# A change to a kernel

A Trainium2 kernel in Tile for eight cores. Each change is traced through the code before it is run; then its result is given, and at the end why.

## The inputs

From the reference program:

~~~python
D_MODEL = 2048
BATCH = 1
SEQ = 128
DEPTH = 2
DEC_BATCH = 1
DEC_SEQ = 256
PAST_LEN = 128
GRID_W = 64
EXPAND = 2
E_MIX = EXPAND * D_MODEL
E_A = E_MIX // 2
E_B = E_MIX - E_A
HEAD_DIM = 128
N_HEADS_A = E_A // HEAD_DIM
NA_ROWS = 8
NA_COLS = 16
NA_QB = 16
NA_KS = NA_QB + NA_COLS
SHORT_CONV = 3
E_C = E_MIX
CONF_CONV = 31
N_EVEN = (DEPTH + 1) // 2
N_ODD = DEPTH // 2
ALPHA = (2.0 * DEPTH) ** 0.25
BETA = (8.0 * DEPTH) ** -0.25
LN_EPS = 1e-5
NEG_BIG = -1e30
kernel_name = "hybrid_natten_shortconv_conformer_dit_step"
_drawn_inputs = setup_float32
def setup_float32(seed: int = 0) -> dict:
    key = jax.random.key(0)
    ks = jax.random.split(key, 24)
    f32 = jnp.float32
    nrm = lambda k, s: jax.random.normal(k, s, f32)
    return {
        "x_prompt": nrm(ks[0], (BATCH, SEQ, D_MODEL)),
        "x_sample": nrm(ks[1], (DEC_BATCH, DEC_SEQ, D_MODEL)),
        "cache_k": nrm(ks[2], (DEC_BATCH, N_EVEN, PAST_LEN, N_HEADS_A, HEAD_DIM)),
        "cache_v": nrm(ks[3], (DEC_BATCH, N_EVEN, PAST_LEN, N_HEADS_A, HEAD_DIM)),
        "c": nrm(ks[4], (DEC_BATCH, D_MODEL)),
        "c_ctx": nrm(ks[5], (D_MODEL,)),
        "w_ada": nrm(ks[6], (DEPTH, D_MODEL, 3 * D_MODEL)) * D_MODEL ** -0.5,
        "b_ada": nrm(ks[7], (DEPTH, 3 * D_MODEL)) * 0.01,
        "ln_g": 1.0 + 0.01 * nrm(ks[8], (DEPTH, D_MODEL)),
        "ln_b": 0.01 * nrm(ks[9], (DEPTH, D_MODEL)),
        "w_in_even": nrm(ks[10], (N_EVEN, D_MODEL, 4 * E_A + 4 * E_B)) * D_MODEL ** -0.5,
        "conv_short_w": nrm(ks[11], (N_EVEN, SHORT_CONV, E_B)) * SHORT_CONV ** -0.5,
        "rpb": 0.02 * nrm(ks[12], (N_EVEN, N_HEADS_A, 2 * NA_ROWS - 1, 2 * NA_COLS - 1)),
        "w_out_even": nrm(ks[13], (N_EVEN, E_MIX, D_MODEL)) * (E_MIX ** -0.5) * BETA,
        "w_in_odd": nrm(ks[14], (N_ODD, D_MODEL, 3 * E_C)) * D_MODEL ** -0.5,
        "conv_conf_w": nrm(ks[15], (N_ODD, CONF_CONV, E_C)) * CONF_CONV ** -0.5,
        "conv_conf_b": 0.01 * nrm(ks[16], (N_ODD, E_C)),
        "ln_conf_g": 1.0 + 0.01 * nrm(ks[17], (N_ODD, E_C)),
        "ln_conf_b": 0.01 * nrm(ks[18], (N_ODD, E_C)),
        "w_out_odd": nrm(ks[19], (N_ODD, E_C, D_MODEL)) * (E_C ** -0.5) * BETA,
    }
def setup_float32(seed=0):
    import zlib
    import numpy as np
    out = dict(_drawn_inputs(seed))
    spreads = {}
    factors = {'cache_k': 4.48,
     'cache_v': 4.059,
     'b_ada': 5.251,
     'ln_g': 12.908,
     'ln_b': 12.911,
     'rpb': 200.0,
     'conv_conf_b': 23.292,
     'ln_conf_g': 200.0,
     'ln_conf_b': 200.0}
    for name, (base, spread) in spreads.items():
        noise = np.random.default_rng([zlib.crc32(name.encode()), seed]).standard_normal(out[name].shape)
        drawn = base * np.exp(spread * noise) if base else spread * noise
        out[name] = __import__('jax').numpy.asarray(drawn.astype(out[name].dtype))
    for name, factor in factors.items():
        out[name] = (out[name] * factor).astype(out[name].dtype)
    return out
def setup_inputs():
    return {k: jnp.asarray(v).astype(jnp.bfloat16) for k, v in setup_float32(0).items()}
~~~

## The kernel

This version passes the check below. Parts that the changes do not touch are left out, as marked.

~~~python
import numpy as np
import concourse.bass as bass
from concourse import mybir
BF = mybir.dt.bfloat16
F32 = mybir.dt.float32
ALU = mybir.AluOpType
ACT = mybir.ActivationFunctionType
AX = mybir.AxisListType
GROUPS = [list(range(8))]
CORES = ("core_a", "core_b", "hbm")
ALPHA = 4.0 ** 0.25
EPS = 1e-5
NEG = -1e30
WARM = 6
def input_shard_spec():
    return {
        "cache_k": (None, None, None, CORES, None),
        "cache_v": (None, None, None, CORES, None),
        "rpb": (None, CORES, None, None),
        "conv_short_w": (None, None, CORES),
        "conv_conf_w": (None, None, CORES),
        "conv_conf_b": (None, CORES),
        "ln_conf_g": (None, CORES),
        "ln_conf_b": (None, CORES),
        "w_out_odd": (None, CORES, None),
    }
def _const_bf():
    ident = np.eye(128, dtype=np.float32)
    sel = np.zeros((128, 2, 32), np.float32)
    for i in range(2):
        for r in range(8):
            for p in range(16):
                sel[r * 16 + p, i, i * 16 + p] = 1.0
    rev = np.zeros((128, 128), np.float32)
    for l in range(2):
        for j in range(64):
            rev[l * 64 + j, l * 64 + 63 - j] = 1.0
    mask = np.zeros((128, 64), np.float32)
    for j in range(64):
        cq = 63 - j
        s = min(max(cq - 8, 0), 48)
        for ck in range(64):
            if not (s <= ck < s + 16):
                mask[j, ck] = NEG
    mask[64:] = mask[:64]
    ones = np.full((128, 1), 1.0 / 4096, np.float32)
    pick = np.zeros((128, 8), np.float32)
    for q in range(4):
        for st in range(2):
            pick[32 * q + st, 2 * q + st] = 1.0
    chan = np.kron(np.eye(32, dtype=np.float32), np.ones((4, 4), np.float32))
    back = np.zeros((128, 4, 32), np.float32)
    for c in range(32):
        for f in range(4):
            back[4 * c + 3 - f, f, c] = 1.0
    return np.concatenate(
        [ident, sel.reshape(128, 64), rev, mask, chan, back.reshape(128, 128), ones, pick], axis=1
    )
def _const_f32():
    avg = np.zeros((128, 128), np.float32)
    for a in range(128):
        for b in range(128):
            if a % 16 == b % 16:
                avg[a, b] = 1.0 / 2048
    return np.concatenate([avg, np.eye(128, dtype=np.float32)], axis=1)
def kernel(tc, ins, outs):
    nc = tc.nc
# ... lines 68 to 71 left out
    with ExitStack() as es:
        wp = es.enter_context(tc.tile_pool(name="w", bufs=6))
        w2 = es.enter_context(tc.tile_pool(name="w2", bufs=4))
        sb = es.enter_context(tc.tile_pool(name="sb", bufs=1))
        tp = es.enter_context(tc.tile_pool(name="tp", bufs=2))
        dr = es.enter_context(tc.tile_pool(name="dr", bufs=1, space=bass.MemoryType.DRAM))
        pm = es.enter_context(tc.tile_pool(name="pm", bufs=4, space=bass.MemoryType.PSUM))
        pa = es.enter_context(tc.tile_pool(name="pa", bufs=2, space=bass.MemoryType.PSUM))
        pt = es.enter_context(tc.tile_pool(name="pt", bufs=2, space=bass.MemoryType.PSUM))
        E_ = mybir.EngineType
        es.enter_context(tc.manual_schedule(engines={E_.PE, E_.SP, E_.Pool, E_.Activation, E_.DVE}))
        def psum_mm():
            return pm.tile([128, 512], F32, name="mm", tag="mm")
        def psum_aux():
            return pa.tile([128, 512], F32, name="aux", tag="aux")
        def psum_tr():
            return pt.tile([128, 1024], BF, name="tr", tag="tr")
        class Group:
            def __init__(self, dsts):
                self.cm = tc.collective(replica_groups=GROUPS, shared_outs=list(dsts), sems=len(dsts))
                self.cc = self.cm.__enter__()
                self.left = len(dsts)
                self.slots = list(zip(dsts, self.cc.sems))
            def reserve(self):
                return self.slots.pop(0)
            def send(self, src, slot=None, repeat=None, rearrange=None, sizes=None):
                dst, r = slot or self.reserve()
                n = self.cc.remote_dma_broadcast_einops(
                    dst, src, remote_sem=r, repeat=repeat, rearrange=rearrange, sizes=sizes
                )
                self.cc.wait_inc(r, n, acquire=[dst])
                self.left -= 1
                if not self.left:
                    self.cm.__exit__(None, None, None)
        grp = {}
        def dap(src, pattern, off=0):
            return bass.AP(src.tensor, src.offset + off, pattern)
        x_in = {"S": ins["x_sample"], "P": ins["x_prompt"]}
        TT = {"S": 256, "P": 128}
        CH = (("S", 0), ("S", 1), ("P", 0))
        crow = sb.tile([32, 128], BF, name="crow")
        nc.scalar.dma_start(out=crow[0:16, :], in_=ins["c"][:, :].rearrange("o (k p) -> (o k) p", p=128))
        nc.scalar.dma_start(out=crow[16:32, :], in_=ins["c_ctx"][:].rearrange("(k p) -> k p", p=128))
        cb = sb.tile([128, 649], BF, name="cb")
# ... lines 116 to 126 left out
        def load_half(t, src2d, start, h):
            nc.sync.dma_start(
                out=t[:, 8 * h : 8 * h + 8, :],
                in_=src2d[h * 1024 : h * 1024 + 1024, bass.ds(start, 256)].rearrange("(k p) c -> p k c", p=128),
            )
        def load_cols(t, src2d, start):
            nc.sync.dma_start(
                out=t[:], in_=src2d[:, bass.ds(start, 256)].rearrange("(k p) c -> p k c", p=128)
            )
        def wtile():
            return wp.tile([128, 16, 256], BF, name="w", tag="w")
        def w2tile():
            t = w2.tile([128, 4608], BF, name="w2", tag="w2")
            return t[:, 0:4096].rearrange("p (k c) -> p k c", k=16)
# ... lines 141 to 146 left out
        brow = sb.tile([12, 128], BF, name="brow")
# ... lines 148 to 150 left out
        for st, mt in (("P", 1), ("S", 2)):
            t = sb.tile([128, mt, 256], BF, name=f"xcol{st}")
            nc.sync.dma_start(out=t[:], in_=x_in[st][0, :, own].rearrange("(m p) c -> p m c", p=128))
            xcol[st] = t
        wseg = {"q": wtile(), "k": wtile()}
        load_cols(wseg["q"], we, pid * 256)
        mhalf = sb.tile([128, 4], F32, name="mhalf")
        nc.gpsimd.memset(mhalf[:], -0.5)
        epsr = sb.tile([128, 2], F32, name="epsr")
        nc.gpsimd.memset(epsr[:, 0:1], 0.0)
        nc.gpsimd.memset(epsr[:, 1:2], EPS)
        crow31 = sb.tile([124, 128], BF, name="crow31")
# ... lines 163 to 165 left out
        bconf = sb.tile([4, 128], BF, name="bconf")
        nc.gpsimd.dma_start(out=bconf[:], in_=ins["conv_conf_b"][0].rearrange("(j c) -> j c", j=4))
        hT = {}
        for st in ("P", "S"):
            hT[st] = sb.tile([128, TT[st] // 128, 8, 256], BF, name=f"hT{st}", tag=f"hT{st}")
        shg = sb.tile([128, 8, 4], F32, name="shg")
        grp["h"] = Group([hT["P"][:, 0], hT["S"][:, 0], hT["S"][:, 1], shg[:]])
        wpad = sb.tile([128, 4, 40], BF, name="wpad")
        nc.gpsimd.memset(wpad[:], 0.0)
        sel4 = sb.tile([128, 4, 4, 32, 4], BF, name="sel4")
# ... lines 176 to 179 left out
        for st in ("S", "P"):
            ups[st] = sb.tile([128, 2, TT[st] + 2], BF, name=f"up{st}")
            for e in (0, TT[st] + 1):
                nc.gpsimd.memset(ups[st][:, :, e : e + 1], 0.0)
        sc = sb.tile([128, 16, 32], BF, name="sc")
# ... lines 185 to 187 left out
        cT = sb.tile([128, 32], F32, name="cT")
        nc.vector.tensor_copy(cT[:], tps[:, 0:32])
        cth = sb.tile([128, 32], F32, name="cth")
        nc.scalar.activation(cth[:], cT[:], ACT.Tanh, scale=0.5)
        cs2 = sb.tile([128, 32], F32, name="cs2")
# ... lines 193 to 200 left out
        def ada_mm(l, q, ps, col, halves=(0, 1), js=(0, 1)):
            w = ada[l, q]
            for j in js:
                for kt in range(16):
                    nc.tensor.matmul(
                        ps[:, col + 2 * j : col + 2 * j + 2],
                        w[:, kt, j * 128 : j * 128 + 128],
                        sc[:, kt, 0:2],
                        start=kt == 0,
                        stop=kt == 15,
                    )
        def ada_out(l, q, ps, col, name, plus=0.0):
            t = sb.tile([128, 2, 2], F32, name=name)
            nc.vector.scalar_tensor_tensor(
                t[:],
                ps[:, col : col + 4].rearrange("p (j s) -> p j s", j=2),
                plus,
                bT[:, :, 3 * l + q : 3 * l + q + 1].broadcast_to([128, 2, 2]),
                ALU.add,
                ALU.add,
            )
            return t
        tps = psum_tr()
        nc.tensor.transpose(tps[:, 0:4], bconf[:], ident[0:4, 0:4])
        pTb = sb.tile([128, 4], BF, name="pTb")
        nc.vector.tensor_copy(pTb[:], tps[:, 0:4])
        nc.tensor.transpose(tps[:, 4:128], crow31[:], ident[0:124, 0:124])
        nc.vector.tensor_scalar(
            wpad[:, :, 4:35], tps[:, 4:128].rearrange("p (t k) -> p t k", t=4), 0.5, None, ALU.mult
        )
        wexp = sb.tile([128, 16, 36], BF, name="wexp")
        bph = sb.tile([128, 16], F32, name="bph")
        def spread4(i, f):
            return sel4[:, i, f].rearrange("p c f -> p (c f)")
        def conv_params(hf):
            ps = psum_aux()
            for n in range(8):
                g = 8 * hf + n
                for f in range(4):
                    nc.tensor.matmul(
                        ps[:, n * 36 : n * 36 + 36],
                        spread4(g % 4, f),
                        wpad[:, g // 4, f : f + 36],
                        start=f == 0,
                        stop=f == 3,
                    )
            if hf:
                for i in range(4):
                    for f in range(4):
                        nc.tensor.matmul(
                            ps[:, 288 + 4 * i : 292 + 4 * i], spread4(i, f), pTb[:], start=f == 0, stop=f == 3
                        )
                nc.vector.tensor_copy(
                    bph[:].rearrange("p (t i) -> p i t", t=4), ps[:, 288:304].rearrange("p (i t) -> p i t", i=4)
                )
            nc.vector.tensor_copy(
                wexp[:, 8 * hf : 8 * hf + 8, :], ps[:, 0:288].rearrange("p (g k) -> p g k", g=8)
            )
        def pe_warm(n):
            ps = psum_mm()
            for _ in range(n):
                nc.tensor.matmul(
                    ps[:], ident, sel4[:, 0].rearrange("p f c g -> p (f c g)"), start=True, stop=True
                )
        conv_params(0)
        xT = {}
        xTt = psum_tr()
        def x_trans(st):
            mt = TT[st] // 128
            xT[st] = xTt[:, 0:256] if st == "P" else xTt[:, 256:768]
            for m in range(mt):
                for j in range(2):
                    nc.tensor.transpose(
                        xT[st][:, (m * 2 + j) * 128 : (m * 2 + j) * 128 + 128],
                        xcol[st][:, m, j * 128 : j * 128 + 128],
                        ident,
                    )
        psA = psum_aux()
        ada_mm(0, 1, psA, 0)
        tps = psum_tr()
        nc.tensor.transpose(tps[:, 0:12], brow[:], ident[0:12, 0:12])
        bT = sb.tile([128, 2, 6], F32, name="bT")
        nc.vector.tensor_copy(bT[:].rearrange("p j q -> p (j q)"), tps[:, 0:12])
        x_trans("P")
        scale0 = ada_out(0, 1, psA, 0, "scale0", 1.0)
        x_trans("S")
        hloc = {}
        for st, ci in (("P", 1), ("S", 0)):
            mt = TT[st] // 128
            loc = sb.tile([128, mt, 2, 128], BF, name=f"hloc{st}")
            hloc[st] = loc
            for j in range(2):
                xv = xT[st][:, 0 : 256 * mt].rearrange("p (m j t) -> p m j t", m=mt, j=2)[:, :, j, :]
                if st == "P":
                    nc.vector.tensor_scalar(loc[:, :, j, :], xv, scale0[:, j, ci : ci + 1], None, ALU.mult)
                else:
                    nc.scalar.activation(loc[:, :, j, :], xv, ACT.Copy, scale=scale0[:, j, ci : ci + 1])
        conv_params(1)
        pe_warm(WARM)
        for st, m in (("P", 0), ("S", 0), ("S", 1)):
            grp["h"].send(hloc[st][:, m].rearrange("p j t -> p (j t)"), repeat="R p f -> S p R f")
        nc.gpsimd.memset(wseg["k"][0:1, 0, 0:1], 0.0)
        prow = sb.tile([14, 128], BF, name="prow")
        nc.gpsimd.dma_start(
            out=prow[0:6, :], in_=ins["conv_short_w"][0].rearrange("k (j c) -> j k c", j=2)
        )
        for n, k in enumerate(("ln_conf_g", "ln_conf_b")):
            nc.gpsimd.dma_start(
                out=prow[6 + 4 * n : 10 + 4 * n, :], in_=ins[k][0].rearrange("(j c) -> j c", j=4)
            )
        load_cols(wseg["k"], we, pid * 256 + 2048)
        ada[0, 0] = w2tile()
        load_cols(ada[0, 0], w_ada[0], pid * 256)
        wseg["v"] = wtile()
        load_cols(wseg["v"], we, pid * 256 + 2 * 2048)
        def load_seg(name, n):
            wseg[name] = wtile()
            load_cols(wseg[name], we, pid * 256 + n * 2048)
        def load_ada(l, q):
            ada[l, q] = w2tile()
            load_cols(ada[l, q], w_ada[l], pid * 256 + q * 2048)
        kc = sb.tile([128, 256], BF, name="kc")
        vc = sb.tile([128, 256], BF, name="vc")
        rpbT = sb.tile([128, 2, 7, 64], BF, name="rpbT")
        cf = sb.tile([128, 256], F32, name="cf")
        avg = cf[:, 0:128]
        xres = sb.tile([128, 3, 256], BF, name="xres")
        gb_t = sb.tile([128, 4, 256], BF, name="gb_t")
        def late_loads():
            load_cols(wseg["ga"], we, pid * 256 + 3 * 2048)
            nc.sync.dma_start(out=cb[:, 128:649], in_=cb_d[:, 128:649])
            nc.sync.dma_start(out=kc[:], in_=ins["cache_k"][0, 0].rearrange("l h d -> l (h d)"))
            nc.sync.dma_start(out=vc[:], in_=ins["cache_v"][0, 0].rearrange("l h d -> l (h d)"))
            rp = ins["rpb"]
            for h in range(2):
                src = rp[0, h]
                for l in range(2):
                    nc.sync.dma_start(
                        out=rpbT[64 * l : 64 * l + 64, h, :, :],
                        in_=bass.AP(
                            src.tensor, h * 465 + (4 - l) * 31 + 15 - 63, [[1, 64], [31, 7], [1, 64]]
                        ),
                    )
            nc.sync.dma_start(out=cf[:], in_=cf_d[:, :])
            load_ada(0, 2)
            load_ada(1, 0)
            load_seg("cg", 5)
            load_ada(1, 1)
            load_ada(1, 2)
            load_seg("xin", 6)
            load_seg("gb", 7)
            load_seg("bg", 4)
            for n, (st, m) in enumerate(CH):
                nc.sync.dma_start(
                    out=xres[:, n, :],
                    in_=x_in[st][0, bass.ds(pid * 16 + m * 128, 16), :].rearrange("p (b c) -> b p c", b=8),
                )
            for n, k in enumerate(("ln_g", "ln_b")):
                for l in range(2):
                    src = ins[k][l, :]
                    nc.sync.dma_start(
                        out=gb_t[:, 2 * n + l, :], in_=dap(src, [[256, 8], [0, 16], [1, 256]])
                    )
        def params():
            tps = psum_tr()
            nc.tensor.transpose(tps[:, 0:14], prow[:], ident[0:14, 0:14])
            pT = sb.tile([128, 14], F32, name="pT")
            nc.vector.tensor_copy(pT[:], tps[:, 0:14])
            pT2 = sb.tile([128, 8], F32, name="pT2")
            nc.vector.tensor_scalar(pT2[:], tps[:, 6:14], 0.5, None, ALU.mult)
            for h in range(2):
                nc.vector.tensor_tensor(
                    rpbT[:, h, :, :],
                    rpbT[:, h, :, :],
                    maskc.unsqueeze(1).broadcast_to([128, 7, 64]),
                    ALU.add,
                )
            tps = psum_tr()
            for h in range(2):
                nc.tensor.transpose(tps[:, h * 128 : h * 128 + 128], kc[:, h * 128 : h * 128 + 128], ident)
            kcT = sb.tile([128, 2, 128], BF, name="kcT")
            nc.vector.tensor_copy(kcT[:].rearrange("p h l -> p (h l)"), tps[:, 0:256])
            pT4 = sb.tile([128, 8], F32, name="pT4")
            nc.vector.tensor_scalar(pT4[:], pT2[:], 0.5, None, ALU.mult)
            return pT, pT2, pT4, kcT
        def h0(st, kt):
            return hT[st][:, :, kt // 2, (kt % 2) * 128 : (kt % 2) * 128 + 128]
        def proj(st, w, hk, mid=None, at=15):
            T = TT[st]
            ps = psum_mm()
            for j in range(2):
                for kt in range(16):
                    nc.tensor.matmul(
                        ps[:, j * T : j * T + T],
                        w[:, kt, j * 128 : j * 128 + 128],
                        hk(st, kt),
                        start=kt == 0,
                        stop=kt == 15,
                    )
                    if isinstance(mid, dict):
                        if j * 16 + kt in mid:
                            mid[j * 16 + kt]()
                    elif j * 16 + kt == at and mid:
                        mid()
            return ps[:, 0 : 2 * T].rearrange("p (j t) -> p j t", j=2)
        def act(st, name, dt=BF, shape=None, tag=None):
            T = TT[st]
            return sb.tile(shape or [128, 2, T], dt, name=f"{name}{st}", tag=f"{tag or name}{st}")
        E = {"S": {}, "P": {}}
        def raw(st, name, mid=None, at=15):
            if st == "P" or mid:
                E[st][name] = proj(st, wseg[name], h0, mid, at)
                return
            ps = psum_mm()
            for m in range(2):
                for j in range(2):
                    for kt in range(16):
                        nc.tensor.matmul(
                            ps[:, j * 256 + m * 128 : j * 256 + m * 128 + 128],
                            wseg[name][:, kt, j * 128 : j * 128 + 128],
                            hT[st][:, m, kt // 2, (kt % 2) * 128 : (kt % 2) * 128 + 128],
                            start=kt == 0,
# ... lines 423 to 425 left out
        def shift_send():
            psA = psum_aux()
            ada_mm(0, 0, psA, 0)
            shift0 = ada_out(0, 0, psA, 0, "shift0")
            grp["h"].send(shift0[:].rearrange("p j s -> p (j s)"), repeat="R p f -> S p R f")
            wseg["ga"] = wtile()
            nc.gpsimd.memset(wseg["ga"][0:1, 0, 0:1], 0.0)
        def shift_apply():
            sh = shg[:].rearrange("p r (j s) -> p (r j) s", j=2)
            shb = sb.tile([128, 16, 2], BF, name="shb")
            nc.vector.tensor_copy(shb[:], sh)
            for st, n, split in (("P", 1, 10), ("S", 0, 11)):
                for kt in range(16):
                    h = h0(st, kt)
                    if kt < split:
                        nc.vector.tensor_scalar(h, h, sh[:, kt, n : n + 1], None, ALU.add)
                    else:
                        nc.scalar.activation(h, h, ACT.Identity, bias=sh[:, kt, n : n + 1])
            ps = psum_aux()
            for n, name in enumerate(("q", "k")):
                for j in range(2):
                    for kt in range(16):
                        nc.tensor.matmul(
                            ps[:, 4 * n + 2 * j : 4 * n + 2 * j + 2],
                            wseg[name][:, kt, j * 128 : j * 128 + 128],
                            shb[:, kt, :],
                            start=kt == 0,
                            stop=kt == 15,
                        )
            bias = sb.tile([128, 2, 2, 2], F32, name="qkb")
            nc.vector.tensor_scalar(
                bias[:, 0].rearrange("p j s -> p (j s)"), ps[:, 0:4], 128.0**-0.5, None, ALU.mult
            )
            nc.vector.tensor_copy(bias[:, 1].rearrange("p j s -> p (j s)"), ps[:, 4:8])
            for st, n in (("P", 1), ("S", 0)):
                q = act(st, "q")
                k = act(st, "k")
                for j in range(2):
                    nc.scalar.activation(
                        q[:, j, :], E[st]["q"][:, j, :], ACT.Identity, bias=bias[:, 0, j, n : n + 1], scale=128.0**-0.5
                    )
                    nc.vector.tensor_scalar(
                        k[:, j, :], E[st]["k"][:, j, :], bias[:, 1, j, n : n + 1], None, ALU.add
                    )
                E[st]["q"] = q
                E[st]["k"] = k
        def do_v(st):
            mt = TT[st] // 128
            ps = pt.tile([128, 512], F32, name="trf", tag="tr") if st == "S" else psum_aux()
            for m in range(mt):
                for kt in range(16):
                    nc.tensor.matmul(
                        ps[:, m * 256 : m * 256 + 256],
                        hT[st][:, m, kt // 2, (kt % 2) * 128 : (kt % 2) * 128 + 128],
                        wseg["v"][:, kt, :],
                        start=kt == 0,
                        stop=kt == 15,
                    )
            E[st]["v"] = act(st, "v", shape=[128, mt, 256])
            nc.scalar.activation(
                E[st]["v"][:].rearrange("p m c -> p (m c)"), ps[:, 0 : mt * 256], ACT.Copy
            )
        def do_ga(st):
            ps = proj(st, wseg["ga"], h0)
            th = act(st, "th", F32)
            nc.scalar.activation(th[:], ps, ACT.Tanh, scale=0.5)
            E[st]["ga"] = act(st, "ga")
            nc.vector.scalar_tensor_tensor(E[st]["ga"][:], th[:], 1.0, ps, ALU.add, ALU.mult)
            E[st]["o"] = act(st, "o", shape=[128, 4, TT[st]])
        def do_cg(st):
            ps = proj(st, wseg["cg"], h0)
            E[st]["cg"] = act(st, "cg")
            nc.scalar.activation(E[st]["cg"][:], ps, ACT.Copy)
        def do_xin(st, mid=None):
            T = TT[st]
            ps = proj(st, wseg["xin"], h0, mid)
            up = ups[st]
            nc.vector.tensor_tensor(up[:, :, 1 : T + 1], ps, E[st]["cg"][:], ALU.mult)
        def do_cv(st):
            T = TT[st]
            up = ups[st]
            cv = act(st, "cv", F32)
            for j in range(2):
                nc.vector.tensor_scalar(
                    cv[:, j, :], up[:, j, 0:T], pT[:, 3 * j : 3 * j + 1], None, ALU.mult
                )
                for k in (1, 2):
                    nc.vector.scalar_tensor_tensor(
                        cv[:, j, :],
                        up[:, j, k : k + T],
                        pT[:, 3 * j + k : 3 * j + k + 1],
                        cv[:, j, :],
                        ALU.mult,
                        ALU.add,
                    )
            E[st]["cv"] = cv
        def do_gb(st, mid=None, at=15):
            E[st]["gbp"] = proj(st, wseg["gb"], h0, mid, at)
        def do_gbe(st):
            ps = E[st]["gbp"]
            cv = E[st]["cv"]
            th = act(st, "th", F32)
            nc.scalar.activation(th[:], ps, ACT.Tanh, scale=0.5)
            sg = act(st, "sg", F32)
            nc.vector.scalar_tensor_tensor(sg[:], th[:], 1.0, ps, ALU.add, ALU.mult)
            nc.vector.scalar_tensor_tensor(cv[:], sg[:], 0.5, cv[:], ALU.mult, ALU.mult)
        def do_bg(st):
            ps = proj(st, wseg["bg"], h0)
            nc.vector.tensor_tensor(E[st]["o"][:, 2:4, :], ps, E[st]["cv"][:], ALU.mult)
        A = {}
        def att_scores(st, h):
            nk = 3 if st == "S" else 1
            K = nk * 128
            e = E[st]
            for m in range(TT[st] // 128):
                ps = psum_aux()
                qm = e["q"][:, h, m * 128 : m * 128 + 128]
                if st == "S":
                    nc.tensor.matmul(
                        ps[:, 0:256],
                        rev,
                        rpbT[:, h, 3 - 2 * m : 7 - 2 * m, :].rearrange("p a b -> p (a b)"),
                        start=True,
                        stop=False,
                    )
                    nc.tensor.matmul(ps[:, 0:256], qm, e["k"][:, h, :], start=False, stop=True)
                    nc.tensor.matmul(ps[:, 256:384], qm, kcT[:, h, :], start=True, stop=True)
                else:
                    nc.tensor.matmul(ps[:, 0:128], qm, e["k"][:, h, :], start=True, stop=True)
                mx = tp.tile([128, 1], F32, name="mx")
                nc.vector.tensor_reduce(mx[:], ps[:, 0:K], axis=AX.X, op=ALU.max, negate=True)
                pe = tp.tile([128, 384], BF, name="pe")
                sm = tp.tile([128, 1], F32, name="sm")
                nc.scalar.activation(pe[:, 0:K], ps[:, 0:K], ACT.Exp, bias=mx[:], accum_out=sm[:])
                A[st, h, m] = pe, sm
        def att_probs(st, h):
            K = 384 if st == "S" else 128
            for m in range(TT[st] // 128):
                pe, sm = A[st, h, m]
                rc = tp.tile([128, 1], F32, name="rc")
                nc.vector.reciprocal(rc[:], sm[:])
                pn = tp.tile([128, 384], BF, name="pn")
                nc.vector.tensor_scalar(pn[:, 0:K], pe[:, 0:K], rc[:], None, ALU.mult)
                A[st, h, m] = pn
        def att_trans(st, h):
            nk = 3 if st == "S" else 1
            K = nk * 128
            pT_ = act(st, f"pT{h}", shape=[128, nk, TT[st]])
            A[st, h] = pT_
            for m in range(TT[st] // 128):
                tps = psum_tr()
                for b in range(nk):
                    nc.tensor.transpose(
                        tps[:, b * 128 : b * 128 + 128], A[st, h, m][:, b * 128 : b * 128 + 128], ident
                    )
                nc.vector.tensor_copy(
                    pT_[:, :, m * 128 : m * 128 + 128],
                    tps[:, 0:K].rearrange("p (b q) -> p b q", b=nk),
                )
        def att_pv(st, h):
            T = TT[st]
            nk = 3 if st == "S" else 1
            e = E[st]
            po = psum_aux()
            for b in range(nk):
                if b < T // 128:
                    vv = e["v"][:, b, h * 128 : h * 128 + 128]
                else:
                    vv = vc[:, h * 128 : h * 128 + 128]
                nc.tensor.matmul(po[:, 0:T], vv, A[st, h][:, b, :], start=b == 0, stop=b == nk - 1)
            nc.vector.scalar_tensor_tensor(
                e["o"][:, h, :], po[:, 0:T], 0.5, e["ga"][:, h, :], ALU.mult, ALU.mult
            )
        def wo_view(tiles):
            v = [t[:].rearrange("p a b -> p (a b)").rearrange("p (k c) -> p k c", k=2) for t in tiles]
            return lambda kt, jc: v[kt // 2][:, kt % 2, jc * 512 : jc * 512 + 512]
        def out_proj(o, tok, wo, group, mid=None, evac=(0, 1, 0, 1)):
            part = tp.tile([128, 2048], BF, name="part")
            slot = group.reserve()
            for jc in range(4):
                ps = psum_mm()
                out_mm(ps[:], o, tok, wo, jc, range(4))
                out_evac(part[:, jc * 512 : jc * 512 + 512], ps[:], evac[jc])
                if jc == 1 and mid:
                    mid()
            group.send(part[:], slot, rearrange="R (S p) f -> S (R p) f")
            return slot[0]
        def out_mm(dst, o, tok, wo, jc, kts, cols=slice(0, 512)):
            for kt in kts:
                nc.tensor.matmul(
                    dst, o[:, kt, tok : tok + 128], wo(kt, jc)[:, cols], start=kt == 0, stop=kt == 3
                )
        def out_evac(dst, ps, eng):
            if eng:
                nc.scalar.activation(dst, ps, ACT.Copy)
            else:
                nc.vector.tensor_copy(dst, ps)
        def out_late(o, tok, wo, group, mid=None, mid2=None):
            part = tp.tile([128, 2048], BF, name="part")
            slot = group.reserve()
            ps = [psum_mm() for _ in range(4)]
            for jc in range(4):
                out_mm(ps[jc][:], o, tok, wo, jc, (0, 1))
            if mid:
                mid()
            for jc in range(4):
                out_mm(ps[jc][:], o, tok, wo, jc, (2, 3))
                out_evac(part[:, jc * 512 : jc * 512 + 512], ps[jc][:], jc % 2)
                if jc == 2 and mid2:
                    mid2()
            group.send(part[:], slot, rearrange="R (S p) f -> S (R p) f")
            return slot[0]
        def out_last(o, tok, wo, group):
            part = tp.tile([128, 2048], BF, name="part")
# ... lines 640 to 652 left out
        def ln_sum(recv, gate, res):
            ps = psum_aux()
            for jc in range(4):
                for i in range(2):
                    nc.tensor.matmul(
                        ps[32 * jc : 32 * jc + 32, 0:256],
                        sel[:, i, :],
                        recv[:, jc * 512 + i * 256 : jc * 512 + i * 256 + 256],
                        start=i == 0,
                        stop=i == 1,
                        tile_position=(0, 32 * jc),
                    )
            z = tp.tile([128, 256], F32, name="z")
            s = tp.tile([128, 2], F32, name="s")
            nc.vector.tensor_tensor(z[:], ps[:, 0:256], gate, ALU.mult)
            nc.vector.scalar_tensor_tensor(
                z[:], res, ALPHA, z[:], ALU.mult, ALU.add, accum_out=s[:, 0:1]
            )
            zq = tp.tile([128, 256], F32, name="zq")
            nc.scalar.activation(zq[:], z[:], ACT.Square, accum_out=s[:, 1:2])
            return z, s
        def ln_stat(z, s):
            pst = psum_aux()
            nc.tensor.matmul(pst[:, 0:2], avg, s[:], start=True, stop=True)
            t = tp.tile([128, 4], F32, name="t")
            nc.vector.tensor_tensor(t[:, 0:2], pst[:, 0:2], epsr[:], ALU.add)
            nc.vector.scalar_tensor_tensor(
                t[:, 2:3], t[:, 0:1], t[:, 0:1], t[:, 1:2], ALU.mult, ALU.subtract, reverse1=True
            )
            nc.gpsimd.tensor_tensor(t[:, 3:4], t[:, 2:3], mhalf[:, 0:1], ALU.pow)
            return t
        def ln_apply(out, z, t, g, b):
            tmp = tp.tile([128, 256], F32, name="tmp")
            nc.vector.scalar_tensor_tensor(tmp[:], z[:], t[:, 0:1], g, ALU.subtract, ALU.mult)
            nc.vector.scalar_tensor_tensor(out, tmp[:], t[:, 3:4], b, ALU.mult, ALU.add)
        vec = {}
        REST = ((0, 2), (1, 0), (1, 1), (1, 2))
        def ada_rest():
            ps = psum_mm()
            for kt in range(16):
                for n, lq in enumerate(REST):
                    nc.tensor.matmul(
                        ps[32 * n : 32 * n + 32, 0:256],
                        sc[:, kt, :],
                        ada[lq][:, kt, :],
                        start=kt == 0,
                        stop=kt == 15,
                        tile_position=(0, 32 * n),
                    )
                for j in range(2 if kt == 0 else 0):
                    for n, (l, q) in enumerate(REST):
                        r = 6 * j + 3 * l + q
                        nc.tensor.matmul(
                            ps[32 * n : 32 * n + 32, j * 128 : j * 128 + 128],
                            ident[0:12, r : r + 1].broadcast_to([12, 32]),
                            brow[:],
                            start=False,
                            stop=False,
                            tile_position=(0, 32 * n),
                        )
            vr = sb.tile([128, 256], BF, name="vr")
            nc.vector.tensor_copy(vr[:], ps[:, 0:256])
            return vr
        def vec_gather(vr):
            ps = psum_aux()
            nc.tensor.matmul(ps[0:8, 0:256], pick, vr[:], start=True, stop=True)
            vrow = sb.tile([8, 256], BF, name="vrow")
            nc.vector.tensor_copy(vrow[:], ps[0:8, 0:256])
            vd = dr.tile([8, 8, 256], BF, name="vd")
            grp["v"] = Group([vd[:], kvf[:]])
            grp["v"].send(vrow[:], repeat="R r c -> S R r c")
            grp["v"].send(kv[:].rearrange("p a b -> p (a b)"), repeat="R p f -> S p R f")
            vt = sb.tile([128, 4, 2, 256], BF, name="vt")
            for n, st in enumerate(("S", "P")):
                for q, name in enumerate(("gate0", "B", "A", "gate1")):
                    vec[name, st] = vt[:, q, n, :]
            return vt, vd[0, 0]
        def vec_affine(st):
            tmp = tp.tile([128, 256], F32, name="tmp")
            nc.vector.scalar_tensor_tensor(tmp[:], vec["A", st], 1.0, gb_t[:, 2, :], ALU.add, ALU.mult)
            nc.vector.tensor_tensor(vec["B", st], tmp[:], vec["B", st], ALU.add)
            nc.vector.scalar_tensor_tensor(vec["A", st], vec["A", st], 1.0, gb_t[:, 0, :], ALU.add, ALU.mult)
        y1 = sb.tile([128, 3, 256], F32, name="y1")
        hT1 = {}
        hbs = {}
        def b_mod(n, z, t):
            st, m = CH[n]
            hbs[n] = tp.tile([128, 256], BF, name="hb")
            ln_apply(hbs[n][:], z, t, vec["A", st], vec["B", st])
        def b_send(n):
            st, m = CH[n]
            hb = hbs[n]
            tps = psum_tr()
            for i in range(2):
                nc.tensor.transpose(
                    tps[:, i * 128 : i * 128 + 128], hb[:, i * 128 : i * 128 + 128], ident
                )
            loc = tp.tile([128, 256], BF, name="hl1")
            nc.scalar.activation(loc[:], tps[:, 0:256], ACT.Copy)
            grp["b" + st].send(loc[:], repeat="R p f -> S p R f")
        def b_keep(n, z, t):
            ln_apply(y1[:, n, :], z, t, gb_t[:, 0, :], gb_t[:, 2, :])
        def h1(st, kt):
            b, hf = kt // 2, kt % 2
            lo = hf * 128 + b * 16
            return hT1[st][:, :, :, lo : lo + 16]
        wct = {}
        cw_left = [(ct, i) for ct in range(4) for i in range(4)]
        def cw(n, eng=nc.vector):
            for _ in range(min(n, len(cw_left))):
                conv_weights(*cw_left.pop(0), eng)
        def conv_weights(ct, i, eng):
            if i == 0:
                t = w2.tile([128, 4608], BF, name="w2", tag="w2")
                wct[ct] = t[:].rearrange("p (i d c g) -> p i d c g", i=4, d=9, c=32)
            eng.tensor_tensor(
                wct[ct][:, i],
                wexp[:, 4 * ct + i, :].rearrange("p (d g) -> p d g", d=9).unsqueeze(2).broadcast_to([128, 9, 32, 4]),
                chan.unsqueeze(1).broadcast_to([128, 9, 32, 4]),
                ALU.mult,
            )
        uph = sb.tile([128, 16, 120], BF, name="uph")
        nc.gpsimd.memset(uph[:], 0.0)
        raw("P", "q")
        raw("S", "q")
        raw("P", "k")
        raw("S", "k", shift_send, 9)
        late_loads()
        shift_apply()
        do_v("P")
        do_v("S")
        pT, pT2, pT4, kcT = params()
        kv = sb.tile([128, 2, 256], BF, name="kv")
        kvf = sb.tile([128, 8, 512], BF, name="kvf", tag="g8")
        do_ga("P")
        tps = psum_tr()
        for h in range(2):
            nc.tensor.transpose(tps[:, h * 128 : h * 128 + 128], E["P"]["k"][:, h, :], ident)
        nc.vector.tensor_copy(kv[:, 0, :], tps[:, 0:256])
        nc.vector.tensor_copy(kv[:, 1, :], E["P"]["v"][:, 0, :])
        do_ga("S")
        att_scores("S", 0)
        att_probs("S", 0)
        do_cg("S")
        att_trans("S", 0)
        att_scores("S", 1)
        att_probs("S", 1)
        vr = ada_rest()
        cw(4)
        do_xin("S")
        att_pv("S", 0)
        att_trans("S", 1)
        do_cv("S")
        do_gb("S", {7: lambda: att_scores("P", 0), 23: lambda: att_scores("P", 1)})
        att_pv("S", 1)
        for h in range(2):
            att_probs("P", h)
        vt, src = vec_gather(vr)
        do_gbe("S")
        cw(1)
        do_bg("S")
        for h in range(2):
            att_trans("P", h)
        wo_e = []
        for half in range(2):
            t = wtile()
            nc.sync.dma_start(
                out=t[:].rearrange("p a b -> p (a b)").rearrange("p (k c) -> p k c", k=2),
                in_=ins["w_out_even"][0, bass.ds(pid * 256 + half * 2048, 256), :].rearrange(
                    "(k p) c -> p k c", p=128
                ),
            )
            wo_e.append(t)
        wo_even = wo_view(wo_e)
        nc.sync.dma_start(
            out=vt[:].rearrange("p q s c -> p (q s c)"), in_=dap(src, [[2048, 8], [0, 16], [1, 2048]])
        )
        for n in range(2):
            nc.sync.dma_start(
                out=outs[2 + n][0, 0].rearrange("t (R h) d -> t R (h d)", R=8),
                in_=kvf[:, :, n * 256 : n * 256 + 256],
            )
        rcv = [sb.tile([128, 2048], BF, name=f"rcv{n}") for n in range(3)]
        hT1["S"] = sb.tile([128, 2, 8, 256], BF, name="h1S", tag="hTS")
        ga = Group([rcv[0][:], rcv[1][:], hT1["S"][:, 0], hT1["S"][:, 1], rcv[2][:]])
        grp["bS"] = ga
        r0 = out_late(E["S"]["o"], 0, wo_even, ga)
        for h in range(2):
            att_pv("P", h)
        cw(1)
        r1 = out_proj(E["S"]["o"], 128, wo_even, ga)
        vec_affine("S")
        zs0 = ln_sum(r0, vec["gate0", "S"], xres[:, 0, :])
        do_cg("P")
        t0 = ln_stat(*zs0)
        b_mod(0, zs0[0], t0)
        zs1 = ln_sum(r1, vec["gate0", "S"], xres[:, 1, :])
        do_xin("P", lambda: b_send(0))
        t1 = ln_stat(*zs1)
        b_mod(1, zs1[0], t1)
        do_gb("P", lambda: b_send(1), 31)
        do_cv("P")
        do_gbe("P")
        do_bg("P")
        r2 = out_late(E["P"]["o"], 0, wo_even, ga)
        vec_affine("P")
        b_keep(0, zs0[0], t0)
        b_keep(1, zs1[0], t1)
        cw(1)
        wod = ins["w_in_odd"][0]
        wod_t = {}
        for key, off in (("a0", 0), ("b0", 4096), ("a1", 256), ("b1", 4352), ("g0", 8192), ("g1", 8448)):
            wod_t[key] = wtile()
            if key == "b1":
                nc.gpsimd.memset(wod_t[key][0:1, 0, 0:1], 0.0)
            for half in range(2):
                load_half(wod_t[key], wod, pid * 512 + off, half)
        wo_o = []
        for half in range(2):
            t = wtile()
            nc.sync.dma_start(
                out=t[:].rearrange("p a b -> p (a b)").rearrange("p (k c) -> p k c", k=2),
                in_=ins["w_out_odd"][0, half * 256 : half * 256 + 256, :].rearrange(
                    "(k p) c -> p k c", p=128
                ),
            )
            wo_o.append(t)
        wo_odd = wo_view(wo_o)
        u = sb.tile([128, 4, 384], BF, name="u")
        uv = sb.tile([128, 16, 96], BF, name="uv", tag="oS")
        uc = sb.tile([128, 4, 384], BF, name="uc", tag="pT1S")
        sq = sb.tile([128, 4, 384], BF, name="sq", tag="sgS")
        g = sb.tile([128, 4, 384], BF, name="g", tag="cvS")
        o = sb.tile([128, 4, 384], BF, name="od", tag="g8")
        OFF = {"S": 0, "P": 256}
        def odd_a(st, half, mid=None, at=15):
            return proj(st, wod_t[f"a{half}"], h1, mid, at)
        def odd_b(st, half, psa, mid=None):
            psb = proj(st, wod_t[f"b{half}"], h1, mid)
            th = act(st, "th", F32)
            nc.scalar.activation(th[:], psb, ACT.Tanh, scale=0.5)
            nc.vector.scalar_tensor_tensor(
                u[:, 2 * half : 2 * half + 2, OFF[st] : OFF[st] + TT[st]], th[:], 1.0, psa, ALU.add, ALU.mult
            )
        def odd_g(st, half):
            odd_g_ev(st, half, odd_g_mm(st, half))
        def odd_g_mm(st, half, mid=None, at=15):
            return proj(st, wod_t[f"g{half}"], h1, mid, at)
        def odd_g_ev(st, half, ps):
            th = act(st, "th", F32)
            nc.scalar.activation(th[:], ps, ACT.Tanh, scale=0.5)
            nc.vector.scalar_tensor_tensor(
                g[:, 2 * half : 2 * half + 2, OFF[st] : OFF[st] + TT[st]], th[:], 1.0, ps, ALU.add, ALU.mult
            )
        def odd_g_one(st, half, j):
            ps = psum_mm()
            for kt in range(16):
                nc.tensor.matmul(
                    ps[:, 0 : TT[st]],
                    wod_t[f"g{half}"][:, kt, j * 128 : j * 128 + 128],
                    h1(st, kt),
                    start=kt == 0,
                    stop=kt == 15,
                )
            return ps[:, 0 : TT[st]]
        def odd_g_tanh(st, j, ps):
            th = sb.tile([128, TT[st]], F32, name=f"thh{j}{st}", tag="thS" if j == 0 else f"thh{j}{st}")
            nc.scalar.activation(th[:], ps, ACT.Tanh, scale=0.5)
            return th
        def odd_g_mul(st, ct, th, ps):
            nc.vector.scalar_tensor_tensor(
                g[:, ct, OFF[st] : OFF[st] + TT[st]], th[:], 1.0, ps, ALU.add, ALU.mult
            )
        def to_phase(half):
            banks = [psum_aux(), psum_aux()]
            banks += [pt.tile([128, 512], F32, name="trf", tag="tr") for _ in range(2)]
# ... lines 929 to 984 left out
        def stats_send():
            pst = psum_aux()
            for m in range(3):
                for n, src in enumerate((uc, sq)):
                    for ct in range(4):
                        nc.tensor.matmul(
                            pst[:, 2 * m + n : 2 * m + n + 1],
                            src[:, ct, m * 128 : m * 128 + 128],
                            avg_bf,
                            start=ct == 0,
                            stop=ct == 3,
                        )
            sl = sb.tile([128, 6], F32, name="sl")
            nc.vector.tensor_copy(sl[:], pst[:, 0:6])
            grp["bP"].send(sl[:], repeat="R p f -> S p R f")
        def stats():
            tot = sb.tile([128, 3, 2], F32, name="tot")
# ... lines 1002 to 1004 left out
            va = sb.tile([128, 3, 2], F32, name="vas")
# ... lines 1006 to 1009 left out
            mr = sb.tile([128, 2, 3], BF, name="mr")
# ... lines 1011 to 1013 left out
        def spread(mr):
            ms = []
            for n in range(2):
# ... lines 1017 to 1025 left out
                t = sb.tile([128, 384], BF, name=f"ms{n}")
# ... lines 1027 to 1032 left out
        th2 = sb.tile([128, 4, 384], BF, name="th2", tag="pT0S")
        def odd_norm(st, mean, rs):
# ... lines 1035 to 1039 left out
            for ct in range(4):
                nc.scalar.activation(
                    th2[:, ct, s], uc[:, ct, s], ACT.Tanh, bias=pT2[:, 4 + ct : 5 + ct], scale=pT2[:, ct : ct + 1]
                )
                nc.vector.tensor_scalar(
                    sq[:, ct, s], uc[:, ct, s], pT4[:, ct : ct + 1], pT4[:, 4 + ct : 5 + ct], ALU.mult, ALU.add
                )
        def odd_gate(st, half=None):
            s = slice(OFF[st], OFF[st] + TT[st])
            c = slice(0, 4) if half is None else slice(2 * half, 2 * half + 2) if half < 2 else slice(half, half + 1)
            nc.vector.tensor_tensor(g[:, c, s], sq[:, c, s], g[:, c, s], ALU.mult)
            nc.vector.scalar_tensor_tensor(o[:, c, s], th2[:, c, s], 1.0, g[:, c, s], ALU.add, ALU.mult)
        def final(n, z, t, group, pieces=1):
            st, m = CH[n]
            yo = tp.tile([128, 256], BF, name="hb")
# ... lines 1055 to 1057 left out
            for e in range(pieces):
                k = 128 // pieces
                group.send(yo[k * e : k * e + k, :], repeat="R (b p) f -> S (R p) b f", sizes={"p": 16})
                stores.append(
                    lambda e=e, w=2048 // pieces, b=8 // pieces: nc.sync.dma_start(
                        out=dst[0, m * 128 : m * 128 + 128, w * e : w * e + w],
                        in_=fin[st][:, m, b * e : b * e + b].rearrange("p b f -> p (b f)"),
# ... lines 1065 to 1067 left out
        hT1["P"] = sb.tile([128, 1, 8, 256], BF, name="h1P", tag="hTP")
        sr = sb.tile([128, 8, 6], F32, name="sr")
        grp["bP"] = Group([hT1["P"][:, 0], sr[:]])
        pa_ = odd_a("S", 0)
        zs2 = ln_sum(r2, vec["gate0", "P"], xres[:, 2, :])
        cw(1)
        odd_b("S", 0, pa_, lambda: None)
        t2 = ln_stat(*zs2)
        b_mod(2, zs2[0], t2)
        pa_ = odd_a("S", 1, lambda: b_send(2), 23)
        b_keep(2, zs2[0], t2)
        cw(4)
        odd_b("S", 1, pa_)
        cw(2)
        pa_ = odd_a("P", 0)
        cw(1)
        odd_b("P", 0, pa_)
        cw(1)
        pa_ = odd_a("P", 1)
        to_phase(0)
# ... lines 1088 to 1095 left out
        from_phase(2)
        pm_ = odd_g_mm("P", 0, {7: lambda: from_phase(3), 23: stats_send})
        odd_g_ev("P", 0, pm_)
        pm_ = odd_g_mm("P", 1)
# ... lines 1100 to 1117 left out
        ms = []
        pm_ = odd_g_mm("S", 0, lambda: ms.extend(spread(tot)), 7)
        mean, rs = ms
        odd_norm("P", mean, rs)
# ... lines 1122 to 1136 left out
        r0 = out_late(
# ... lines 1138 to 1140 left out
            go,
            lambda: zs2.extend(ln_sum(r2, vec["gate1", "P"], y1[:, 2, :])),
            lambda: t2.append(ln_stat(*zs2)),
        )
        final(2, zs2[0], t2[0], go)[0]()
# ... lines 1146 to 1153 left out
        tc.add_manual_dep(
# ... lines 1155 to 1162 left out
~~~

## The check

Each version is built for the chip and then run in the instruction-level simulator with its race detector on. The run must end, and the outputs must be finite and agree with the reference within bounds. A version can fail by a data race, a semaphore race, a deadlock, NaN or inf, wrong values, a read of memory that it has not written, or a refusal by the build. The simulator fills memory that was never written with NaN and refuses most reads of bytes that still belong to an earlier tile. Tile gives a tile its slot at its first write; tiles of one tag take their slots in the order in which the code first writes them, while other ready work may be reordered; a deadlock over slots is found when the kernel is built.

## Change 1, to the kernel above

~~~diff
--- before.py
+++ after.py
@@ -11,7 +11,7 @@
 ALPHA = 4.0 ** 0.25
 EPS = 1e-5
 NEG = -1e30
-WARM = 6
+WARM = 1
 def input_shard_spec():
     return {
         "cache_k": (None, None, None, CORES, None),
@@ -262,7 +262,6 @@
                 nc.tensor.matmul(
                     ps[:], ident, sel4[:, 0].rearrange("p f c g -> p (f c g)"), start=True, stop=True
                 )
-        conv_params(0)
         xT = {}
         xTt = psum_tr()
         def x_trans(st):
@@ -295,6 +294,7 @@
                     nc.vector.tensor_scalar(loc[:, :, j, :], xv, scale0[:, j, ci : ci + 1], None, ALU.mult)
                 else:
                     nc.scalar.activation(loc[:, :, j, :], xv, ACT.Copy, scale=scale0[:, j, ci : ci + 1])
+        conv_params(0)
         conv_params(1)
         pe_warm(WARM)
         for st, m in (("P", 0), ("S", 0), ("S", 1)):
@@ -342,13 +342,13 @@
                         ),
                     )
             nc.sync.dma_start(out=cf[:], in_=cf_d[:, :])
+            load_seg("cg", 5)
+            load_seg("xin", 6)
             load_ada(0, 2)
             load_ada(1, 0)
-            load_seg("cg", 5)
+            load_seg("gb", 7)
             load_ada(1, 1)
             load_ada(1, 2)
-            load_seg("xin", 6)
-            load_seg("gb", 7)
             load_seg("bg", 4)
             for n, (st, m) in enumerate(CH):
                 nc.sync.dma_start(
@@ -529,8 +529,8 @@
             sg = act(st, "sg", F32)
             nc.vector.scalar_tensor_tensor(sg[:], th[:], 1.0, ps, ALU.add, ALU.mult)
             nc.vector.scalar_tensor_tensor(cv[:], sg[:], 0.5, cv[:], ALU.mult, ALU.mult)
-        def do_bg(st):
-            ps = proj(st, wseg["bg"], h0)
+        def do_bg(st, mid=None, at=15):
+            ps = proj(st, wseg["bg"], h0, mid, at)
             nc.vector.tensor_tensor(E[st]["o"][:, 2:4, :], ps, E[st]["cv"][:], ALU.mult)
         A = {}
         def att_scores(st, h):
@@ -781,10 +781,10 @@
         shift_apply()
         do_v("P")
         do_v("S")
-        pT, pT2, pT4, kcT = params()
         kv = sb.tile([128, 2, 256], BF, name="kv")
         kvf = sb.tile([128, 8, 512], BF, name="kvf", tag="g8")
         do_ga("P")
+        pT, pT2, pT4, kcT = params()
         tps = psum_tr()
         for h in range(2):
             nc.tensor.transpose(tps[:, h * 128 : h * 128 + 128], E["P"]["k"][:, h, :], ident)
@@ -797,20 +797,20 @@
         att_trans("S", 0)
         att_scores("S", 1)
         att_probs("S", 1)
-        vr = ada_rest()
-        cw(4)
         do_xin("S")
         att_pv("S", 0)
         att_trans("S", 1)
         do_cv("S")
         do_gb("S", {7: lambda: att_scores("P", 0), 23: lambda: att_scores("P", 1)})
         att_pv("S", 1)
+        vr = ada_rest()
         for h in range(2):
             att_probs("P", h)
-        vt, src = vec_gather(vr)
         do_gbe("S")
-        cw(1)
-        do_bg("S")
+        cw(2)
+        vg = []
+        do_bg("S", lambda: vg.extend(vec_gather(vr)), 7)
+        vt, src = vg
         for h in range(2):
             att_trans("P", h)
         wo_e = []
@@ -839,7 +839,7 @@
         r0 = out_late(E["S"]["o"], 0, wo_even, ga)
         for h in range(2):
             att_pv("P", h)
-        cw(1)
+        cw(3)
         r1 = out_proj(E["S"]["o"], 128, wo_even, ga)
         vec_affine("S")
         zs0 = ln_sum(r0, vec["gate0", "S"], xres[:, 0, :])
~~~

### Trace

1. Hunks in order.
 - `WARM` goes from 6 to 1: fewer matmuls into one "mm" bank that nothing reads.
 - `conv_params(0)` moves behind the `hloc` writes: one "aux" tile, `wexp[:, 0:8]`.
 - In `late_loads`, `cg` and `xin` now precede `load_ada(0, 2)`, and `gb` comes before `load_ada(1, 1)`: tags "w" and "w2", SP queue.
 - `do_bg` gains `mid, at`.
 - `params()` moves behind `do_ga("P")`: "tr" tiles, `pT`, `rpbT`, `kcT`.
 - `ada_rest()` moves behind `att_pv("S", 1)`. Its `cw(4)` goes, the later `cw(1)` becomes `cw(2)`, and `vec_gather` runs inside `do_bg("S")` at index 7.
 - The `cw(1)` before `out_proj` becomes `cw(3)`.

2. `pe_warm(1)` still takes one "mm" tile with `start=True, stop=True`, so the slot rotation is unchanged. Its operands `ident` and `sel4` are the same as before. Nothing reads the result.

3. Does `conv_params(0)` find its inputs, and does "aux" still turn? `wpad[:, :, 4:35]` and `pTb` are written above `pe_warm`'s definition. The "aux" order is now psA, conv 0, conv 1. Conv 1 needs psA's slot, which the DVE read in `scale0 = ada_out(...)` frees, and that read is issued before either `wexp` copy. `wexp` is first read by `conv_weights`, much later. The `xTt` bank is unaffected: its first write still follows the `brow` transpose.

4. SP queue and tag "w" (6 slots): q 0, k 1, v 2, ga 3, cg 4, xin 5, gb 0, bg 1, then the two `wo_e` tiles at 2 and 3. `gb` waits until q is released by the bias matmuls in `shift_apply`. Could that release need something queued on SP behind `gb`? `shift_apply` reads `shg`, `hT` and the q and k weights. The shift itself needs `ada[0, 0]`, loaded before `late_loads`. `ada[1, 1]`, `ada[1, 2]`, `bg`, `xres` and `gb_t` sit behind `gb`, and none feeds `shift_apply`. No cycle appears.

5. Tag "w2" (4 slots): the early ada(0,1), ada(0,0), (0,2), (1,0), (1,1), (1,2), then `wct[0]` to `wct[3]`. The relative order is kept. (1,1) waits on `ada_mm(0, 1)` and (1,2) on `shift_send`, both issued early. `wct[0]` needs the slot of (0,2), read by `ada_rest`. `cw(2)` now stands after `ada_rest`, so the release is ahead of it on PE. `cw(3)` opens `wct[1]` in the slot of (1,0), also released by `ada_rest`.

6. `params()` after `do_ga("P")`: who needs its results in between? `do_ga` uses only `wseg["ga"]`, `th` and `ga`. `kcT` and the masked `rpbT` are first read in `att_scores("S", 0)`, and `pT` in `do_cv("S")`, both later. The "tr" order is the `do_v("S")` bank, two `params` tiles, then the kv tile. Each is evacuated before the slot is needed again. Closed.

7. "mm" around the moved `ada_rest`: gaP, gaS, cgS, xinS, gbS, ada_rest, bgS. `gbp` is the only one held across others, until `do_gbe("S")`. `ada_rest` takes gaS's bank and `do_bg` takes cgS's, both already read by instructions issued earlier. The four row-tiled accumulations in `ada_rest` write partitions 32n to 32n+31, separate quadrants. The Trainium skill's PSUM page states that groups in different quadrants of a bank do not disturb each other. `vr` covers 128 rows.

8. `vec_gather` inside `do_bg`: `j * 16 + kt == 7` is true once, so `vg` receives two items and `vt, src = vg` unpacks. Its "aux" tile follows att_scores P0, P1 and att_pv S1. With two slots it needs P1's, read by the `mx` reduction on DVE and the Exp on ACT, both issued inside `do_gb`. The `pick` matmul writes another bank than the open `bg` accumulation, so those bits survive. `kv` was written after `do_ga("P")`. The `vt` load uses `src` only after `do_bg` returns. Closed.

9. Do the `cw` counts still cover all conv weights? `cw_left` has 4 × 4 = 16 entries, and each call pops at most n. Printed calls before the change: 4 (after `ada_rest`), 1, 1, 1 (after `b_keep(1)`), 1 (after `ln_sum` for r2), 4, 2, 1, 1, a total of 16, all ahead of `to_phase(0)`. After the change: 2, 3, 1, 1, 4, 2, 1, 1, a total of 15.

10. By hand: `cw(2)` does (0,0), (0,1). `cw(3)` does (0,2), (0,3), (1,0). Then (1,1); (1,2); 4 give (1,3) to (2,2); 2 give (2,3), (3,0); then (3,1); then (3,2). Entry (3,3) stays in the list, so `wct[3][:, 3]`, columns 3456 to 4607 of its "w2" tile, has no printed writer.

11. What lies in those bytes? `wct[3]` takes a slot that ada(1,2) or another ada tile used. Columns 3456 to 4095 hold that earlier tile's weights, and 4096 to 4607 were never written, as ada tiles fill only 4096 columns. A convolution over 16 groups reads every `wct[ct][:, i]`. The conv body and the lines after `to_phase(0)` are left out, so a further `cw` there cannot be excluded. The `min(n, len(cw_left))` guard would allow one. The printed calls of the passing version sum to exactly 16, which suggests that none is needed elsewhere.

12. Remaining place: `cw(3)` on DVE ahead of the `out_proj` evacuations only delays them, since `chan` and `wexp` are ready.

13. Weighing: slots, banks and queue order close. The one open fault is the missing sixteenth conv weight block, certain on every schedule unless an unseen line flushes the list. The forecast is that the convolution of the last channel group will read bytes which the `wct[3]` tile never wrote, and that the simulator will refuse the read.

Verdict before the run: it reads memory that it has not written, or goes out of bounds (chance of passing: 34 in 100).

### Result

The version read memory that it had not written, or went out of bounds.

~~~text
concourse.bass_interp.WorkerFailure: Worker process crashed during simulation: 1 (exit code 1), 2 (exit code 1), 3 (exit code 1), 4 (exit code 1), 5 (exit code 1), 6 (exit code 1), 7 (exit code 1), 8 (exit code 1)
Worker 1 raised RuntimeError: Attempt to read data for sbuf tensor w2_1748 (id: 179) accessed memory that's potentially conflicting with
- w2_574 (line 139, id: 55)
(The other workers' errors are in this exception's `raised`, and on stderr.)
~~~

## Trying a fix

Steps 9 to 11 found this fault: 15 printed calls' worth of `cw` for 16 entries. `w2_1748` is likely `wct[3]`, and `w2_574`, made at line 139 in `w2tile`, the ada tile before it in that slot. One more entry is owed; `cw(3)` becoming `cw(4)` restores the old running total of 6 there.

~~~diff
--- before.py
+++ after.py
@@ -840,5 +840,5 @@
         for h in range(2):
             att_pv("P", h)
-        cw(3)
+        cw(4)
         r1 = out_proj(E["S"]["o"], 128, wo_even, ga)
         vec_affine("S")
~~~

The counts become 2, 4, 1, 1, 4, 2, 1, 1, which is 16, so `wct[3][:, 3]` gets its writer before `to_phase(0)`. The added entry is (1,1), in a tile that `cw(3)` already opened, so no slot or byte is added, and `wct[2]` and `wct[3]` open at their old calls. What remains is a second fault that the crash hid, for example around the moved `vec_gather` or `ada_rest`; the trace closes both, so a pass is expected. Chance of passing: 88 in 100.

The patched version passed the check.

The run confirms that one more `cw` entry ahead of `to_phase(0)` closes the refused read; it was not run on a chip. The patch cures the fault: (3, 3) now gets its writer. No part of the change is given up, and one more DVE multiply stands before the evacuations of `out_proj`. By the count, the missing unit could also be added to another printed `cw` call. Which ada tile held the slot was inferred, as the try's "likely" says.

## Why change 1 failed

The deciding rule comes from the code: only `cw` pops pairs from `cw_left` into `conv_weights`, the one printed writer of `wct[ct][:, i]`, so its portions must add up to the list's length before the convolution reads the last block. The passing kernel was protected by 4+1+1+1+1+4+2+1+1 = 16 and by nothing else that is printed. On a chip the short count would do harm: the convolution would multiply by old ada weights and leftover bytes, giving wrong values (not run).

The trace in hindsight. The forecast was right. Step 9 decided it with the sums 16 and 15; step 10 named the missing pair (3, 3) and step 11 the old bytes. Step 6 says too much with "only": `do_ga` also reads `hT` through `h0` and takes an "mm" bank, but neither comes from `params()`, so its conclusion holds. Step 7 has a false word: it calls the accumulations in `ada_rest` row-tiled. With `tile_position=(0, 32 * n)` and output partitions 32n to 32n+31 they are column tiles, all on row tile 0. The step's conclusion about separate quadrants holds, and the forecast does not rest on the word.

Step 11 rested partly on left-out lines: whether a further `cw` follows `to_phase(0)`, and that the convolution reads every block. The refused read, and the pass once the sum is 16 again, bear out the reading that no unseen call fills the block in time. By the slot order its "ada(1,2) or another ada tile" narrows to ada (1,2), if the left-out lines open no further "w2" tile. The patched version keeps all the other edits of the change, so the queue, PSUM and `vec_gather` doubts closed in steps 3 to 8 pass this check.

To carry over. When a change redistributes calls that drain a fixed work list in counted portions, add up the portions ahead of each reader and check that they reach every entry it reads, up to the list's length for the last one; a `min(n, len(...))` guard hides an excess, and nothing in it reports a shortfall.
